# A change to a kernel

A Trainium2 kernel in Tile. Each change is traced through the code before it is run; then its result is given, and at the end why.

## The reference

~~~python
import math
import jax, jax.numpy as jnp
from jax import lax
import numpy as np
D_MODEL = 2048
BATCH = 1
SEQ = 1024
DEPTH = 1
D_MIX = D_MODEL
POOL_WIDTH = D_MIX // 2
SSM_WIDTH = D_MIX - POOL_WIDTH
POOL_WINDOWS = (2, 4, 8, 16)
N_POOL_GROUPS = len(POOL_WINDOWS)
POOL_GROUP = POOL_WIDTH // N_POOL_GROUPS
SSM_GROUP = 16
N_SSM_GROUPS = SSM_WIDTH // SSM_GROUP
SSM_STATE = 64
PLE_DIM = 256
EPS = 1e-6
DT_MIN = 1e-3
DT_MAX = 1e-1
A_RE_MAX = -1e-4
kernel_name = "hybrid_pool_s5_parallel_heads"
def rmsnorm(x, gain):
    x32 = x.astype(jnp.float32)
    y = x32 * lax.rsqrt(jnp.mean(x32 * x32, axis=-1, keepdims=True) + EPS)
    return (y * gain.astype(jnp.float32)).astype(x.dtype)
def pool_mixer(u, w_pool, pool_scale):
    B, L, _ = u.shape
    ug = u.astype(jnp.float32).reshape(B, L, N_POOL_GROUPS, POOL_GROUP)
    t = jnp.arange(L)
    outs = []
    for g, w in enumerate(POOL_WINDOWS):
        v = ug[:, :, g]
        cs = jnp.cumsum(v, axis=1)
        lagged = jnp.pad(cs, ((0, 0), (w, 0), (0, 0)))[:, :L]
        count = jnp.minimum(t + 1, w).astype(jnp.float32)[None, :, None]
        outs.append((cs - lagged) / count - v)
    pooled = jnp.stack(outs, axis=2)
    mixed = jnp.einsum('blgc,gcd->blgd', pooled, w_pool.astype(jnp.float32))
    out = mixed.reshape(B, L, POOL_WIDTH) * pool_scale.astype(jnp.float32)
    return out.astype(u.dtype)
def _scan_combine(e1, e2):
    ar1, ai1, br1, bi1 = e1
    ar2, ai2, br2, bi2 = e2
    ar = ar2 * ar1 - ai2 * ai1
    ai = ar2 * ai1 + ai2 * ar1
    br = ar2 * br1 - ai2 * bi1 + br2
    bi = ar2 * bi1 + ai2 * br1 + bi2
    return (ar, ai, br, bi)
def ssm_mixer(u, a_re, a_im, log_dt, b_re, b_im, c_re, c_im, d_skip, w_glu):
    B, L, _ = u.shape
    f32 = jnp.float32
    u32 = u.astype(f32).reshape(B, L, N_SSM_GROUPS, SSM_GROUP)
    lam_re = jnp.minimum(a_re.astype(f32), A_RE_MAX)
    lam_im = a_im.astype(f32)
    dt = jnp.exp(log_dt.astype(f32))[:, None]
    mag = jnp.exp(lam_re * dt)
    ang = lam_im * dt
    ab_re = mag * jnp.cos(ang)
    ab_im = mag * jnp.sin(ang)
    den = lam_re * lam_re + lam_im * lam_im
    n_re = ab_re - 1.0
    n_im = ab_im
    q_re = (n_re * lam_re + n_im * lam_im) / den
    q_im = (n_im * lam_re - n_re * lam_im) / den
    br = b_re.astype(f32)
    bi = b_im.astype(f32)
    bb_re = q_re[..., None] * br - q_im[..., None] * bi
    bb_im = q_re[..., None] * bi + q_im[..., None] * br
    bu_re = jnp.einsum('blgc,gnc->blgn', u32, bb_re)
    bu_im = jnp.einsum('blgc,gnc->blgn', u32, bb_im)
    shp = (1, L, N_SSM_GROUPS, SSM_STATE)
    a_re_t = jnp.broadcast_to(ab_re[None, None], shp)
    a_im_t = jnp.broadcast_to(ab_im[None, None], shp)
    _, _, s_re, s_im = lax.associative_scan(
        _scan_combine, (a_re_t, a_im_t, bu_re, bu_im), axis=1)
    y = (jnp.einsum('blgn,gcn->blgc', s_re, c_re.astype(f32))
         - jnp.einsum('blgn,gcn->blgc', s_im, c_im.astype(f32))
         + d_skip.astype(f32).reshape(N_SSM_GROUPS, SSM_GROUP) * u32)
    y = y.reshape(B, L, SSM_WIDTH)
    g = jax.nn.gelu(y)
    hg = g @ w_glu.astype(f32)
    out = hg[..., :SSM_WIDTH] * jax.nn.sigmoid(hg[..., SSM_WIDTH:])
    return out.astype(u.dtype)
def setup_inputs(seed: int = 0) -> dict:
    key = jax.random.key(seed)
    ks = jax.random.split(key, 20)
    f32 = jnp.float32
    n = lambda k, shape, s: jax.random.normal(k, shape, f32) * s
    x = jax.random.normal(ks[0], (BATCH, SEQ, D_MODEL), f32)
    p = jax.random.normal(ks[1], (DEPTH, BATCH, SEQ, PLE_DIM), f32)
    norm_gain = 1.0 + n(ks[2], (DEPTH, D_MODEL), 0.02)
    w_in = n(ks[3], (DEPTH, D_MODEL, 2 * D_MIX), D_MODEL ** -0.5)
    w_pool = n(ks[4], (DEPTH, N_POOL_GROUPS, POOL_GROUP, POOL_GROUP), POOL_GROUP ** -0.5)
    pool_scale = 1.0 + n(ks[5], (DEPTH, POOL_WIDTH), 0.02)
    a_re = -0.5 + n(ks[6], (DEPTH, N_SSM_GROUPS, SSM_STATE), 0.01)
    a_im = (math.pi * jnp.arange(SSM_STATE, dtype=f32))[None, None, :] + n(
        ks[7], (DEPTH, N_SSM_GROUPS, SSM_STATE), 0.01)
    log_dt = jax.random.uniform(ks[8], (DEPTH, N_SSM_GROUPS), f32,
                                math.log(DT_MIN), math.log(DT_MAX))
    b_scale = (2.0 * SSM_GROUP) ** -0.5
    b_re = n(ks[9], (DEPTH, N_SSM_GROUPS, SSM_STATE, SSM_GROUP), b_scale)
    b_im = n(ks[10], (DEPTH, N_SSM_GROUPS, SSM_STATE, SSM_GROUP), b_scale)
    c_scale = SSM_STATE ** -0.5
    c_re = n(ks[11], (DEPTH, N_SSM_GROUPS, SSM_GROUP, SSM_STATE), c_scale)
    c_im = n(ks[12], (DEPTH, N_SSM_GROUPS, SSM_GROUP, SSM_STATE), c_scale)
    d_skip = n(ks[13], (DEPTH, SSM_WIDTH), 1.0)
    w_glu = n(ks[14], (DEPTH, SSM_WIDTH, 2 * SSM_WIDTH), SSM_WIDTH ** -0.5)
    w_out = n(ks[15], (DEPTH, D_MIX, D_MODEL), D_MIX ** -0.5)
    w_ple = n(ks[16], (DEPTH, PLE_DIM, D_MODEL), PLE_DIM ** -0.5)
    w_ple_gate = n(ks[17], (DEPTH, D_MODEL, D_MODEL), D_MODEL ** -0.5)
    final_gain = 1.0 + n(ks[18], (D_MODEL,), 0.02)
    return {"x": x, "p": p, "norm_gain": norm_gain, "w_in": w_in, "w_pool": w_pool,
            "pool_scale": pool_scale, "a_re": a_re, "a_im": a_im, "log_dt": log_dt,
            "b_re": b_re, "b_im": b_im, "c_re": c_re, "c_im": c_im, "d_skip": d_skip,
            "w_glu": w_glu, "w_out": w_out, "w_ple": w_ple, "w_ple_gate": w_ple_gate,
            "final_gain": final_gain}
def reference(x, p, norm_gain, w_in, w_pool, pool_scale, a_re, a_im, log_dt, b_re, b_im,
              c_re, c_im, d_skip, w_glu, w_out, w_ple, w_ple_gate, final_gain):
    h = x
    for i in range(DEPTH):
        hn = rmsnorm(h, norm_gain[i])
        proj = hn @ w_in[i]
        pool_in = proj[..., :POOL_WIDTH]
        pool_gate = proj[..., POOL_WIDTH:2 * POOL_WIDTH]
        ssm_in = proj[..., 2 * POOL_WIDTH:2 * POOL_WIDTH + SSM_WIDTH]
        ssm_gate = proj[..., 2 * POOL_WIDTH + SSM_WIDTH:]
        ya = pool_mixer(pool_in, w_pool[i], pool_scale[i]) * jax.nn.silu(pool_gate)
        yb = ssm_mixer(ssm_in, a_re[i], a_im[i], log_dt[i], b_re[i], b_im[i],
                       c_re[i], c_im[i], d_skip[i], w_glu[i]) * jax.nn.silu(ssm_gate)
        h = h + jnp.concatenate([ya, yb], axis=-1) @ w_out[i]
        h = h + (p[i] @ w_ple[i]) * jax.nn.sigmoid(h @ w_ple_gate[i])
    return rmsnorm(h, final_gain)
_drawn_inputs = setup_inputs
def setup_inputs(seed=0):
    import zlib
    import numpy as np
    out = dict(_drawn_inputs(seed))
    spreads = {}
    factors = {'norm_gain': 5.666,
     'pool_scale': 22.026,
     'a_re': 64.0,
     'a_im': 41.92,
     'log_dt': 42.184,
     'b_re': 58.896,
     'b_im': 58.88,
     'c_re': 59.28,
     'c_im': 58.264,
     'final_gain': 8.054,
     'p': 7.946,
     'w_ple': 7.938,
     'w_ple_gate': 8.0}
    for name, (base, spread) in spreads.items():
        noise = np.random.default_rng([zlib.crc32(name.encode()), seed]).standard_normal(out[name].shape)
        drawn = base * np.exp(spread * noise) if base else spread * noise
        out[name] = __import__('jax').numpy.asarray(drawn.astype(out[name].dtype))
    for name, factor in factors.items():
        out[name] = (out[name] * factor).astype(out[name].dtype)
    return out
~~~

## The kernel

This version passes the check below. Parts that the changes do not touch are left out, as marked.

~~~python
from contextlib import ExitStack
import concourse.bass as bass
import concourse.tile as tile
from concourse import mybir
from concourse._compat import with_exitstack
from concourse.masks import make_identity
F32 = mybir.dt.float32
F32R = mybir.dt.float32r
I32 = mybir.dt.int32
AF = mybir.ActivationFunctionType
ALU = mybir.AluOpType
PSUM = bass.MemoryType.PSUM
DRAM = bass.MemoryType.DRAM
P = 128
L = 1024
HT = 512
D = 2048
KD = D // P
W = 1024
KW = W // P
G = 64
N = 64
C = 16
T = 8
NC = L // T
EPS = 1e-6
A_RE_MAX = -1e-4
MAGIC = 12582912.0
NAW = 4
LW = 1
S0 = 40
X0, X1, X2 = 4, 6, 12
NW = 6
@with_exitstack
def hybrid_trunk(ctx: ExitStack, tc: tile.TileContext, x, p, norm_gain, w_in, w_pool, pool_scale,
# ... lines 36 to 52 left out
    cst = ctx.enter_context(tc.tile_pool(name="cst", bufs=1))
    s_p = ctx.enter_context(tc.tile_pool(name="s_p", bufs=32))
    q_p = ctx.enter_context(tc.tile_pool(name="q_p", bufs=2))
    r_p = ctx.enter_context(tc.tile_pool(name="r_p", bufs=3))
    w_p = ctx.enter_context(tc.tile_pool(name="w_p", bufs=NW))
    st_p = ctx.enter_context(tc.tile_pool(name="st_p", bufs=11))
    mm_p = ctx.enter_context(tc.tile_pool(name="mm_p", bufs=4, space=PSUM))
    aux_p = ctx.enter_context(tc.tile_pool(name="aux_p", bufs=4, space=PSUM))
    dr = ctx.enter_context(tc.tile_pool(name="dr", bufs=1, space=DRAM))
    ctx.enter_context(tc.manual_schedule())
    xT_d = dr.tile([D, L], F32, name="xT_d")
    u_d = dr.tile([W, T, NC], F32, name="u_d")
    g_d = dr.tile([W, T, NC], F32, name="g_d")
    sg_d = dr.tile([W, L], F32, name="sg_d")
    pg_d = dr.tile([W, L], F32, name="pg_d")
    ya_d = dr.tile([W, L], F32, name="ya_d")
    yb_d = dr.tile([W, L], F32, name="yb_d")
    cm_d = dr.tile([5, 4, 4 * P, HT], F32, name="cm_d")
    e_d = dr.tile([3 * HT, L], F32, name="e_d")
    en_d = dr.tile([L, HT], F32, name="en_d")
    ps_d = dr.tile([3 * HT, L], F32, name="ps_d")
    wl_d = dr.tile([D, HT], F32, name="wl_d")
    z_d = dr.tile([3 * HT, L], F32, name="z_d")
    gq_d = dr.tile([W, L], F32, name="gq_d")
    B_d = dr.tile([P, G, P], F32, name="B_d")
    L_d = dr.tile([P, G, P], F32, name="L_d")
    K_d = dr.tile([G * C * P + P], F32, name="K_d")
    def st(dt=F32, shape=(P, HT), name="st"):
        return st_p.tile(list(shape), dt, tag="st", name=name)
    def slot(name):
        return s_p.tile([P, 2, HT], F32R, tag="S", name=name)
    def aux(name="aux"):
        return aux_p.tile([P, HT], F32, tag="aux", name=name)
    def f(ap):
        return ap.bitcast(F32)
    def tt(eng, o, a, b, op):
        eng.tensor_tensor(out=o, in0=a, in1=b, op=op)
    def ts(eng, o, a, s1, op0, s2=None, op1=None):
        if op1 is None:
            eng.tensor_scalar(out=o, in0=a, scalar1=s1, scalar2=None, op0=op0)
        else:
            eng.tensor_scalar(out=o, in0=a, scalar1=s1, scalar2=s2, op0=op0, op1=op1)
    def stt(o, a, s, b, op0, op1):
        dve.scalar_tensor_tensor(out=o, in0=a, scalar=s, in1=b, op0=op0, op1=op1)
    ident = cst.tile([P, P], F32, name="ident")
    make_identity(nc, ident)
    ones = cst.tile([P, P], F32, name="ones")
    dve.memset(ones, 1.0)
    inv = cst.tile([P, 16], F32, name="inv")
    for i in range(16):
        pool.memset(inv[:, i:i + 1], 1.0 / (i + 1))
    sgn = cst.tile([P, 2], F32, name="sgn")
# ... lines 105 to 108 left out
    mhalf = cst.tile([P, 4], F32, name="mhalf")
    pool.memset(mhalf, -0.5)
    AR = cst.tile([P, 64], F32, name="AR")
    AI = cst.tile([P, 64], F32, name="AI")
    AR2 = cst.tile([P, 64], F32, name="AR2")
    AI2 = cst.tile([P, 64], F32, name="AI2")
    tA = cst.tile([P, 64], F32, name="tA")
    tB = cst.tile([P, 64], F32, name="tB")
    dT = cst.tile([64, 16], F32, name="dT")
    same = cst.tile([64, C], F32, name="same")
    parT = cst.tile([P, 24], F32, name="parT")
    mask = cst.tile([P, T], F32, name="mask")
# ... lines 121 to 124 left out
    rstd = cst.tile([P, L], F32, tag="rs", name="rstd")
    ssq = cst.tile([P, 2, 4, 9], F32, name="ssq")
    rs4 = cst.tile([P, 2, 4], F32, name="rs4")
    chunks = []
    steps = []
    def chunk(ap, nk):
        chunks.append({"ap": ap, "nk": nk, "raw": None, "last": None})
        return len(chunks) - 1
    def step(ch, kk, mats, pre=(), post=()):
        chunks[ch]["last"] = len(steps)
        steps.append({"ch": ch, "kk": kk, "mats": mats, "pre": list(pre), "post": list(post),
                      "w": None, "nw": 1, "dur": 1.28 * len(mats)})
    def wide_step(ch, mats, post=()):
        if ch is not None:
            chunks[ch]["last"] = len(steps)
        steps.append({"ch": ch, "kk": None, "mats": mats, "pre": [], "post": list(post),
                      "w": None, "nw": 0 if ch is None else 2, "dur": 0.64 * len(mats)})
    acts = {}
    banks = {}
    bg = []
    clock = [0.0, 0.0]
    late = []
    def store(o, i, n=1):
        late.append([n, o, i])
    def emit_stores(every=False):
        for e in list(late):
            e[0] -= 1
            if e[0] < 0 or every:
                late.remove(e)
                sp.dma_start(out=e[1], in_=e[2])
    def load(c):
        ch = chunks[c]
        ch["raw"] = r_p.tile([P, 4, P], F32, tag="raw", name="raw")
        o = ch["raw"][:, 0:ch["nk"]]
        if len(ch["ap"].shape) == 2:
            o = o.rearrange("p a c -> p (a c)")
        sp.dma_start(out=o, in_=ch["ap"])
    def split(s):
        sd = steps[s]
        if sd["ch"] is None and sd["kk"] is None:
            return
        if sd["kk"] == "s":
            src = sd["src"]()
            w = [w_p.tile([P, 2, 2, P], F32R, tag="w", name="w").rearrange(
                "p a b c -> p (a b) c") for _ in range(2)]
            act.copy(out=w[0], in_=src)
            tt(dve, w[1], src, f(w[0]), ALU.subtract)
            sd["w"] = w
            return
        if sd["kk"] is None:
            raw = chunks[sd["ch"]]["raw"].rearrange("p a c -> p (a c)")
            sd["w"] = split_wide(raw)
            return
        raw = chunks[sd["ch"]]["raw"][:, sd["kk"]:sd["kk"] + 2]
        w = w_p.tile([P, 2, 2, P], F32R, tag="w", name="w")
        act.copy(out=w[:, 0], in_=raw)
        tt(dve, w[:, 1], raw, f(w[:, 0]), ALU.subtract)
        sd["w"] = w
    def split_wide(raw):
        hi, lo = (w_p.tile([P, 2, 2, P], F32R, tag="w", name="w").rearrange(
            "p a b c -> p (a b c)") for _ in range(2))
        act.copy(out=hi, in_=raw)
        tt(dve, lo, raw, f(hi), ALU.subtract)
        return hi, lo
    def run_mats(s):
        sd = steps[s]
        w = sd["w"]
        if sd["kk"] == "s":
# ... lines 193 to 202 left out
            return
        if sd["kk"] is None:
            for key, new, ak, cols, wk, start, stop, *part in sd["mats"]:
                part = part[0] if part else slice(0, HT)
                if start:
                    banks[key] = new()
                hi, lo = w or acts[wk]
                a = acts[ak]
                for j, (ai, b) in enumerate(((0, hi), (0, lo), (1, hi))):
                    pe.matmul(out=banks[key][:, part], lhsT=a[:, ai, cols], rhs=b[:, part],
                              start=start and j == 0, stop=stop and j == 2)
            return
        for key, ks, start, stop in sd["mats"]:
            if start:
                banks[key] = mm_p.tile([P, HT], F32, tag="mm", name="mm")
        for i in range(2):
            for j, (wi, ai) in enumerate(((0, 0), (0, 1), (1, 0))):
                for key, ks, start, stop in sd["mats"]:
                    a = acts[ks[i]]
                    pe.matmul(out=banks[key], lhsT=w[:, wi, i], rhs=a[:, ai],
                              start=start and i == 0 and j == 0, stop=stop and i == 1 and j == 2)
    SA = 4
    state = {"split": 0, "load": 0}
    def emit_loads():
        while state["load"] < len(chunks):
            c = state["load"]
            if c >= 3 and chunks[c - 3]["last"] >= state["split"]:
                return
            load(c)
            state["load"] += 1
    def emit(s):
        emit_loads()
        emit_stores()
        while (state["split"] <= min(s + SA, len(steps) - 1)
               and sum(d["nw"] for d in steps[s:state["split"] + 1]) <= NW):
            ch = steps[state["split"]]["ch"]
            if ch is not None and ch >= state["load"]:
                emit_loads()
                if ch >= state["load"]:
                    break
            split(state["split"])
            state["split"] += 1
        sd = steps[s]
        for fn in sd["pre"]:
            fn()
        while clock[1] <= clock[0]:
            for g in list(bg):
                if next(g, "end") == "end":
                    bg.remove(g)
            clock[1] += 2.56
        run_mats(s)
        clock[0] += sd["dur"]
        for fn in sd["post"]:
            fn()
        sd["w"] = None
    def block(wap, ks, halves, akey, bkey, post):
        n = len(ks)
        for c0 in range(0, n, 4):
            nk = min(4, n - c0)
            ch = chunk(wap[:, c0:c0 + nk], nk)
            for kk in range(0, nk, 2):
                k = c0 + kk
                mats = [((bkey, h), [(akey(ks[k + i]), h) for i in range(2)], k == 0, k + 2 == n)
                        for h in halves]
                last = k + 2 == n
                step(ch, kk, mats, post=[(lambda h=h: post(h)) for h in halves] if last else ())
    def mm():
        return mm_p.tile([P, HT], F32, tag="mm", name="mm")
    PRODS = ("11", "12", "s2", "s3", "s1", "s4", "22")
    def unit_load(u, w, ks, c1, c2):
        u["raw"] = q_p.tile([P, 2, 4, 2, 256], F32, tag="Q", name="wq")
        for kh in range(2):
            k0 = ks + 4 * kh
            if c2 == c1 + 256:
                sp.dma_start(out=u["raw"][:, kh].rearrange("p k n c -> p k (n c)"),
                             in_=w[:, k0:k0 + 4, c1:c1 + 512])
            else:
                for n, c in enumerate((c1, c2)):
                    sp.dma_start(out=u["raw"][:, kh, :, n], in_=w[:, k0:k0 + 4, c:c + 256])
    def unit(u, name, slab, post):
        def quad(kh, n):
            return u["raw"][:, kh, :, n]
        def sums(i):
            if i == 2:
                u["t3"] = s_p.tile([P, 4, 256], F32, tag="S", name="t3")
                tt(dve, u["t3"], quad(1, 1), quad(0, 1), ALU.subtract)
            elif i == 3:
                tt(dve, quad(0, 1), quad(0, 1), quad(0, 0), ALU.subtract)
            elif i == 4:
                tt(dve, quad(0, 0), quad(0, 0), u["t3"], ALU.add)
            elif i == 8:
                tt(dve, quad(1, 0), quad(1, 0), quad(0, 0), ALU.subtract)
        wq = {"11": lambda: quad(0, 0), "12": lambda: quad(1, 0), "s2": lambda: quad(0, 0),
              "s3": lambda: u["t3"], "s1": lambda: quad(0, 1), "s4": lambda: quad(1, 1),
              "22": lambda: quad(1, 0)}
        bank = {"11": "a", "12": "f", "s2": "a", "s3": "e", "s1": "a", "s4": "a", "22": "e"}
        new = {"11": mm, "12": mm, "s3": aux}
        s0 = len(steps)
        for i, prod in enumerate(PRODS):
            for b in range(2):
                def src(prod=prod, b=b, i=2 * i + b):
                    sums(i)
                    return wq[prod]()[:, :, b * P:(b + 1) * P]
                steps.append({"ch": None, "kk": "s", "src": src, "pre": [], "w": None, "nw": 2,
                              "mats": ((name, bank[prod], b), new.get(prod), slab, prod, None),
                              "post": [lambda prod=prod, b=b: post(prod, b)], "dur": 2.72})
        return s0
    cmt = {}
    def pair(src, i, h):
        return src[i * P:(i + 1) * P, h * HT:(h + 1) * HT]
    def sums_load(j, src, kp, pr_):
        q = [s_p.tile([P, 2, HT], F32, tag="S", name="cq") for _ in range(2)]
        cmt["q", j, kp] = q
        for h in range(2):
            for i in range(2):
                sp.dma_start(out=q[h][:, i], in_=pair(src, pr_[i], h))
    def sums_make(j, kp):
        q = cmt.pop(("q", j, kp))
        a11, a12, a21, a22 = q[0][:, 0], q[0][:, 1], q[1][:, 0], q[1][:, 1]
        s1 = st(name="cs")
        tt(dve, s1, a21, a22, ALU.add)
        tt(dve, a21, a11, a21, ALU.subtract)
        tt(dve, a11, s1, a11, ALU.subtract)
        tt(dve, a12, a12, a11, ALU.subtract)
        for i, t in enumerate((s1, a11, a21, a12)):
            store(cm_d[j, i, kp * P:(kp + 1) * P], t, 2)
    def comb_load(j, src, prod, kp, pr_):
        sl = cmt[j, prod, kp] = slot("cb")
        if prod[0] == "s":
            i = cm_d[j, int(prod[1]) - 1, kp * P:(kp + 1) * P]
        else:
            i = pair(src, pr_[int(prod[1]) - 1], int(prod[0]) - 1)
        sp.dma_start(out=f(sl[:, 1]), in_=i)
    def comb_split(slab, j, prod, kp):
        sl = cmt.pop((j, prod, kp))
        acts[slab, prod, kp] = sl
        act.copy(out=sl[:, 0], in_=f(sl[:, 1]))
        tt(dve, sl[:, 1], f(sl[:, 1]), f(sl[:, 0]), ALU.subtract)
    xq = {}
    def x_load(h, j, half=None):
        def ld(o, c, n):
            sp.dma_start(out=o, in_=x[h * HT:(h + 1) * HT, c:c + n].rearrange(
                "(t q) c -> q t c", q=P))
# ... lines 346 to 350 left out
        if h:
            t = s_p.tile([P, 4, 256], F32, tag="S", name="xs")
        else:
            if j % 4 == 0 and not half:
                xq["t"] = q_p.tile([P, 4, 4, 256], F32, tag="Q", name="xq")
            t = xq["t"][:, j % 4]
        xq[h, j] = [t[:, :, 0:P], t[:, :, P:]]
        xq["w", h, j] = t
        if half is None:
            ld(t, j * 256, 256)
        else:
            ld(xq[h, j][half], j * 256 + half * P, P)
    def x_proc(h, j, ds=(0, 1)):
        for d in ds:
            xr = xq[h, j][d]
            k = 2 * j + d
            b = aux()
            for i in range(4):
                pe.transpose(b[:, i * P:(i + 1) * P], xr[:, i], ident)
# ... lines 370 to 373 left out
            ts(dve, sl[:, 0], xt, parT[:, k:k + 1], ALU.mult)
            stt(sl[:, 1], xt, parT[:, k:k + 1], f(sl[:, 0]), ALU.mult, ALU.subtract)
            store(xT_d[k * P:(k + 1) * P, h * HT:(h + 1) * HT], xt, 2)
    def x_sq(h, j):
        junk = st(name="junk")
# ... lines 379 to 389 left out
    def x_rstd_a(h):
        dve.tensor_reduce(out=rs4[:, h], in_=ssq[:, h, :, 0:8 + h], axis=mybir.AxisListType.X, op=ALU.add)
        ts(dve, rs4[:, h], rs4[:, h], 1.0 / D, ALU.mult, EPS, ALU.add)
        tt(pool, rs4[:, h], rs4[:, h], mhalf, ALU.pow)
    def x_rstd_d(h):
        dg = st(name="dg")
        for i in range(4):
            ts(dve, dg[:, i * P:(i + 1) * P], ident, rs4[:, h, i:i + 1], ALU.mult)
        xq["dg", h] = dg
    def x_rstd_b(h):
        b = aux()
        dg = xq.pop(("dg", h))
        for i in range(4):
            pe.matmul(out=b[:, i * P:(i + 1) * P], lhsT=ones, rhs=dg[:, i * P:(i + 1) * P],
                      start=True, stop=True)
        act.copy(out=rstd[:, h * HT:(h + 1) * HT], in_=b)
    def rs(h):
        return rstd[:, h * HT:(h + 1) * HT]
    def u_post(mb):
        def post(h):
            o = st(name="u")
            b = banks.pop((("u", mb), h))
            tt(dve, o.rearrange("p (t k) -> p k t", t=T), b.rearrange("p (k t) -> p k t", t=T),
               rs(h).rearrange("p (k t) -> p k t", t=T), ALU.mult)
            store(u_d[mb * P:(mb + 1) * P, :, h * 64:(h + 1) * 64],
                  o.rearrange("p (t k) -> p t k", t=T))
        return post
    held = []
    def gate_post(nm, mb, dst):
        def post(h):
            b = banks.pop(((nm, mb), h))
            tt(dve, b, b, rs(h), ALU.mult)
            s = st(name="gs")
            act.activation(out=s, in_=b, func=AF.Sigmoid)
            held.append((s, b))
            if h:
                for i in range(2):
                    s, b = held.pop(0)
                    tt(dve, s, s, b, ALU.mult)
                    store(dst[mb * P:(mb + 1) * P, i * HT:(i + 1) * HT], s, 2)
        return post
    def hn_key(k):
        return ("hn", k)
    ALLK = list(range(KD))
    def in_cols(col):
        return w_in[:, :, col * P:(col + 1) * P]
    def u_raw(mb):
        o = xq["u", mb] = st(name="u")
        dve.tensor_copy(out=o.rearrange("p (t k) -> p t k", t=T),
                        in_=banks.pop((("u", mb), 0)).rearrange("p (k t) -> p t k", t=T))
    def u_scale(mb):
        o = xq.pop(("u", mb))
        ov = o.rearrange("p (t k) -> p t k", t=T)
        tt(dve, ov, ov, rs(0).rearrange("p (k t) -> p t k", t=T), ALU.mult)
        store(u_d[mb * P:(mb + 1) * P, :, 0:64], ov)
    NH = 4
# ... lines 446 to 462 left out
    for (h, j), at in first.items():
        at = max(1, at - X1)
# ... lines 465 to 470 left out
        at = first[h, 7] - 4
# ... lines 472 to 474 left out
    for mb in range(NH):
        steps[max(first[1, 0], first[0, 7] - X1 + 8) + mb]["pre"].append(lambda mb=mb: u_scale(mb))
    for mb in range(NH, KW):
        block(in_cols(16 + mb), ALLK, (0, 1), hn_key, ("u", mb), u_post(mb))
    pr = {}
    def wait(n):
        for _ in range(n):
            yield
    def both(*gens):
        gens = list(gens)
        while gens:
            gens = [g for g in gens if next(g, "end") != "end"]
            yield
    def ss_prep():
        qa = q_p.tile([P, 4096], F32, tag="Q", name="qa")
        qb = q_p.tile([P, 4096], F32, tag="Q", name="qb")
        PR = qa[:, 0:576].rearrange("p (i g) -> p i g", i=9)
        PI = qa[:, 576:1152].rearrange("p (i g) -> p i g", i=9)
# ... lines 493 to 602 left out
        def bc(v):
            return v.unsqueeze(2).to_broadcast([P, G, C])
# ... lines 605 to 617 left out
    def bc4(v, g0):
        return v[:, g0:g0 + 4].unsqueeze(2).to_broadcast([P, 4, T, C])
    def pw(v, g0, i0):
        return v[:, i0:i0 + T, g0:g0 + 4].rearrange("p i g -> p g i").unsqueeze(3).to_broadcast(
            [P, 4, T, C])
    def bi4(v, g0):
        return v[:, g0:g0 + 4].unsqueeze(3).to_broadcast([P, 4, C, T])
    def pi4(v, g0):
        return v[:, g0:g0 + 4].unsqueeze(2).to_broadcast([P, 4, C, T])
# ... lines 627 to 738 left out
    V = {}
    def u_rows(dst, g0):
        sp.dma_start(out=dst.rearrange("p (g k) -> p g k", g=4),
                     in_=u_d.rearrange("(g c) t k -> (c t) g k", c=C)[:, g0:g0 + 4])
    def ss_v():
        for i in range(2):
            V[i] = q_p.tile([P, 64, 64], F32, tag="Q", name="V")
        tiles = {}
        def ld(g0):
            if g0 < G:
                bt = st(name="vb")
                ut = st(name="vu")
                sp.dma_start(out=bt.rearrange("p (g m) -> p g m", g=4), in_=B_d[:, g0:g0 + 4])
                u_rows(ut, g0)
                tiles[g0] = bt, ut
# ... lines 754 to 777 left out
    def cmul(eng, cur, prev, ar, ai, t1, t2):
        tt(eng, t1, prev, ar, ALU.mult)
        n = len(prev.shape)
        a, b = ("p (r c) -> p r c", 1) if n == 2 else ("p k (r c) -> p k r c", 2)
        sw = prev.rearrange(a, r=2)
        sw = sw[:, ::-1] if n == 2 else sw[:, :, ::-1]
        tt(eng, t2.rearrange(a, r=2), sw, ai.rearrange(a, r=2), ALU.mult)
        tt(eng, cur, cur, t1, ALU.add)
        tt(eng, cur, cur, t2, ALU.add)
    def bulk(cur, prev):
        n = cur.shape[1]
        t1 = st(name="t1")[:, 0:n * 64].rearrange("p (k c) -> p k c", c=64)
        t2 = st(name="t2")[:, 0:n * 64].rearrange("p (k c) -> p k c", c=64)
        cmul(dve, cur, prev, AR.unsqueeze(1).to_broadcast([P, n, 64]),
             AI.unsqueeze(1).to_broadcast([P, n, 64]), t1, t2)
# ... lines 793 to 821 left out
        def ld(g0):
            if g0 >= G:
                return
            ttl, ut, lt = (st(name=nm) for nm in ("yt", "yu", "yl"))
            kr = K_d[g0 * C * P:]
            sp.dma_start(out=ttl.rearrange("p (g m) -> p g m", g=4),
                         in_=bass.AP(tensor=kr.tensor, offset=kr.offset,
                                     ap=[[C, P], [C * P, 4], [1, P]]))
            u_rows(ut, g0)
            sp.dma_start(out=lt.rearrange("p (g m) -> p g m", g=4), in_=L_d[:, g0:g0 + 4])
            tiles[g0] = [lt, ttl, ut]
        def mask_t(g0):
            if g0 >= G:
                return
            tm = st(name="ytm")
            tt(pool, tm.rearrange("p (g c i) -> p g i c", g=4, i=T),
               tiles[g0][1].rearrange("p (g i c) -> p g i c", g=4, i=T),
               mask.unsqueeze(1).unsqueeze(3).to_broadcast([P, 4, T, C]), ALU.mult)
            tiles[g0][1] = tm
# ... lines 841 to 894 left out
    def ssm():
        yield from ss_prep()
        yield from both(ss_b(), ss_l())
        yield
        yield from ss_v()
        y = ss_y()
        for i, _ in enumerate(ss_scan()):
            if i in (31, 34):
                next(y)
            yield
        yield from y
        bg_ssm.clear()
    steps[S0]["pre"].append(lambda: bg.append(ssm()))
    for mb in range(KW):
        block(in_cols(24 + mb), ALLK, (0, 1), hn_key, ("sg", mb), gate_post("sg", mb, sg_d))
    for mb in range(KW):
        block(in_cols(8 + mb), ALLK, (0, 1), hn_key, ("pg", mb), gate_post("pg", mb, pg_d))
    pw_t = {}
    def pool_start(gi):
        pw_t["f", gi] = q_p.tile([P, 4, L], F32, tag="Q", name="pf")
    def v_post(mb):
        def post(h):
            if ("f", mb // 2) not in pw_t:
                pool_start(mb // 2)
            b = banks.pop((("pi", mb), h))
            v = pw_t["f", mb // 2][:, mb % 2, h * HT:(h + 1) * HT]
            tt(dve, v, b, rs(h), ALU.mult)
        return post
    def pool_win(gi, m):
# ... lines 924 to 946 left out
        if m == 0:
            pw_t["r", gi] = q_p.tile([P, 2, 2, L], F32R, tag="Q", name="pd")
# ... lines 949 to 956 left out
    def pg_load(mb):
        for h in range(2):
            pgt[mb, h] = st(name="pgt")
            sp.dma_start(out=pgt[mb, h], in_=pg_d[mb * P:(mb + 1) * P, h * HT:(h + 1) * HT])
    def ya_post(mb):
        def post(h):
            b = banks.pop((("pm", mb), h))
            g = pgt.pop((mb, h))
            stt(g, b, parT[:, 16 + mb:17 + mb], g, ALU.mult, ALU.mult)
            store(ya_d[mb * P:(mb + 1) * P, h * HT:(h + 1) * HT], g)
        return post
    def in_block(mb, halves=(0, 1)):
        block(in_cols(mb), ALLK, halves, hn_key, ("pi", mb), v_post(mb))
        if 1 in halves:
            steps[-1]["post"].append(lambda: bg.append(pool_win(mb // 2, mb % 2)))
    def pool_mm(gi):
        for m in range(2):
            mb = 2 * gi + m
            s0 = len(steps)
            wv = w_pool[gi].rearrange("(k q) c -> q k c", q=P)[:, :, m * P:(m + 1) * P]
            block(wv, [2 * gi, 2 * gi + 1], (0, 1), lambda k: ("pd", k), ("pm", mb), ya_post(mb))
            steps[s0 - 1]["pre"].append(lambda mb=mb: pg_load(mb))
# ... lines 979 to 994 left out
    i_last1 = len(steps)
    ygt = {}
    def g_load(kp, h):
        for i in range(2):
            t = ygt["r", i] = st(name="gt")
            sp.dma_start(out=t.rearrange("p (t k) -> p t k", t=T),
                         in_=g_d[(kp + 4 * i) * P:(kp + 4 * i + 1) * P, :, h * 64:(h + 1) * 64])
    def g_turn(kp, h):
        assert not bg_ssm
        for i in range(2):
            t = ygt.pop(("r", i)).rearrange("p (t k) -> p t k", t=T)[:, ::-1]
            q = ygt["q", h, i] = st(name="gq")
            act.copy(out=q.rearrange("p (k t) -> p k t", t=T), in_=t.rearrange("p t k -> p k t"))
            if (h, i) != (1, 0):
                store(pair(gq_d, kp + 4 * i, h), q, 0)
        if h:
            s1 = ygt["s1"] = st(name="cs")
            tt(dve, s1, ygt["q", 1, 0], ygt["q", 1, 1], ALU.add)
            del ygt["q", 1, 1]
            return
        s1, a11, a12, a21 = ygt.pop("s1"), *(ygt.pop(("q", *k)) for k in ((0, 0), (0, 1), (1, 0)))
        s2, s4 = (st(name="cs") for _ in range(2))
        tt(dve, s2, s1, a11, ALU.subtract)
        tt(dve, a21, a11, a21, ALU.subtract)
        tt(dve, s4, a12, s2, ALU.subtract)
        for i, t in enumerate((s1, s2, a21, s4)):
            store(cm_d[2, i, kp * P:(kp + 1) * P], t, 1)
    def sg_load(mb, h):
        ygt["sg", mb, h] = st(name="sgt")
        sp.dma_start(out=ygt["sg", mb, h], in_=pair(sg_d, mb, h))
    def glu_post(j):
        def post(prod, b):
            name = ("g", j)
            mb = 2 * j + b
            if prod in ("11", "s2", "s3"):
                k = {"11": ("a", 0, "a"), "s2": ("a", 1, "a"), "s3": ("b", 1, "e")}[prod]
                t = ygt[k[0], mb, k[1]] = st(name="t" + k[0])
                act.copy(out=t, in_=banks[name, k[2], b])
            elif prod == "12":
                t = ygt["a", mb, 0]
                tt(dve, t, banks[name, "f", b], t, ALU.add)
                tt(dve, t, t, ygt.pop(("sg", mb, 0)), ALU.mult)
            elif prod == "s1":
                t = ygt["b", mb, 1]
                tt(dve, t, banks[name, "a", b], t, ALU.add)
                act.activation(out=t, in_=t, func=AF.Sigmoid)
                tt(dve, t, t, ygt.pop(("sg", mb, 1)), ALU.mult)
            elif prod == "s4":
                s = st(name="sb")
                act.activation(out=s, in_=banks[name, "a", b], func=AF.Sigmoid)
                t = ygt.pop(("a", mb, 0))
                tt(dve, t, t, s, ALU.mult)
                store(pair(yb_d, mb, 0), t)
            elif prod == "22":
                t = ygt.pop(("a", mb, 1))
                tt(dve, t, banks[name, "e", b], t, ALU.add)
                tt(dve, t, t, ygt.pop(("b", mb, 1)), ALU.mult)
                store(pair(yb_d, mb, 1), t)
        return post
    hl = {}
    def p_load(k, h):
        hl["p", k, h] = st(name="pl")
        sp.dma_start(out=hl["p", k, h].rearrange("q (t c) -> q t c", t=4),
                     in_=p[h * HT:(h + 1) * HT, k * P:(k + 1) * P].rearrange(
                         "(t q) c -> q t c", q=P))
    def p_proc(k, h):
        t = hl.pop(("p", k, h))
        b = aux()
        for i in range(4):
            pe.transpose(b[:, i * P:(i + 1) * P], t[:, i * P:(i + 1) * P], ident)
        sl = slot("p")
        acts[("p", k), h] = sl
        act.copy(out=sl[:, 0], in_=b)
        tt(dve, sl[:, 1], b, f(sl[:, 0]), ALU.subtract)
    def e_post(m):
        def post(h):
            t = st(name="et")
            act.copy(out=t, in_=banks.pop((("em", m), h)))
            store(pair(e_d, m, h), t)
        return post
    def en_post(h, tb):
        t = st(name="et")
        act.copy(out=t, in_=banks.pop(("en", h, tb)))
        store(en_d[h * HT + tb * P:h * HT + (tb + 1) * P], t)
    def tok(tb):
        return slice(tb * P, (tb + 1) * P)
    def p_key(k):
        return ("p", k)
    assert len(steps) == i_last1
    for m in range(12):
        if m == 8:
            pool_mm(1)
        block(w_ple[:, :, m * P:(m + 1) * P], [0, 1], (0, 1), p_key, ("em", m), e_post(m))
    for h in range(2):
        for k in range(2):
            wide_step(chunk(w_ple[:, k, 3 * HT:], 4),
                      [(("en", h, tb), mm, (("p", k), h), tok(tb), None, k == 0, k == 1)
                       for tb in range(4)],
                      post=[lambda tb=tb, h=h: en_post(h, tb) for tb in range(4)] if k else ())
    for i in range(4):
        steps[i_last0 - 6 + 3 * i]["pre"].append(lambda i=i: p_load(i % 2, i // 2))
        steps[i_last0 + 1 + 3 * i]["pre"].append(lambda i=i: p_proc(i % 2, i // 2))
    i_glu = len(steps)
    gu = []
    for j in range(4):
        u = {}
        s0 = unit(u, ("g", j), ("g", 0), glu_post(j))
        gu.append((u, s0))
        for b in range(2):
            for at, h in ((1, 0), (7, 1)):
                steps[s0 + at + b]["pre"].append(lambda mb=2 * j + b, h=h: sg_load(mb, h))
    for i, at in enumerate((i_glu - 6, i_glu - 1, gu[1][1] + 2, gu[2][1] + 2)):
        steps[at]["pre"].append(lambda u=gu[i][0], i=i: unit_load(
            u, w_glu, 0, 256 * i, W + 256 * i))
    for i in range(8):
        at = i_g + 5 * i
# ... lines 1111 to 1113 left out
    def o_post(n, cg):
        def post(prod, b):
            name = ("o", n, cg)
            def add(c, h, t):
                pool.dma_start(out=pair(xT_d, 4 * cg + 2 * c + b, h), in_=t, accum_op=ALU.add)
            if prod in ("11", "s2", "s3", "s4"):
                k, c, h = {"11": ("a", 0, 0), "s2": ("a", 0, 1), "s3": ("e", 1, 1),
                           "s4": ("a", 1, 0)}[prod]
                t = ot[c, h, b] = st(name="ot")
                act.copy(out=t, in_=banks[name, k, b])
                if prod == "s4":
                    add(c, h, ot.pop((c, h, b)))
                return
            k, c, h = {"12": ("f", 0, 0), "s1": ("a", 1, 1), "22": ("e", 0, 1)}[prod]
            t = ot.pop((c, h, b))
            tt(dve, t, banks[name, k, b], t, ALU.add)
            add(c, h, t)
# ... lines 1131 to 1137 left out
    i_c = units[0][1]
    zt = {}
    def z_load(src, mb, h, key):
        zt[key, mb, h] = st(name="z" + key)
        sp.dma_start(out=zt[key, mb, h], in_=pair(src, mb, h))
    def gate_out(n, mb, h, t):
        if n == 0:
            store(pair(ps_d, mb, h), t)
            return
        act.activation(out=t, in_=t, func=AF.Sigmoid)
        tt(dve, t, t, zt.pop(("e", mb, h)), ALU.mult)
        pool.dma_start(out=pair(z_d, mb, h), in_=t, accum_op=ALU.add)
    def n_post(n, cg):
        def post(prod, b):
            name = ("n", n, cg)
            k, c, h, first, last = {
                "11": ("a", 0, 0, 1, 0), "12": ("f", 0, 0, 0, 1), "s2": ("a", 0, 1, 1, 0),
                "s3": ("e", 1, 1, 1, 0), "s1": ("a", 1, 1, 0, 1), "s4": ("a", 1, 0, 1, 1),
                "22": ("e", 0, 1, 0, 1)}[prod]
            mb = 4 * cg + 2 * c + b
            if first and n == 0:
                t = zt["s", mb, h] = st(name="zs")
                act.copy(out=t, in_=banks[name, k, b])
            else:
                t = zt["s", mb, h]
                tt(dve, t, banks[name, k, b], t, ALU.add)
            if last:
                gate_out(n, mb, h, zt.pop(("s", mb, h)))
        return post
    for n in range(2):
# ... lines 1168 to 1179 left out
    for cg in range(3):
        steps[units[5 + cg][1] + 8]["pre"].append(lambda cg=cg: sp.dma_start(
            out=z_d[cg * HT:(cg + 1) * HT], in_=xT_d[cg * HT:(cg + 1) * HT]))
    i_d = len(steps)
    for i, (u, s0) in enumerate(units):
        at = (units[i - 1] if i else gu[3])[1] + 2
        ul = ((w_out, 8 * (i // 4), 512 * (i % 4)) if i < 8 else
              (w_ple_gate, 8 * ((i - 8) // 3), 512 * ((i - 8) % 3)))
        steps[at]["pre"].append(lambda u=u, ul=ul: unit_load(u, *ul, ul[2] + 256))
    prs = [(kp, kp + 4) for kp in range(4)]
    srcs = {0: ya_d, 1: yb_d, 2: gq_d, 3: xT_d[0:W], 4: xT_d[W:]}
    for j, s0, d in ((0, gu[1][1], 6), (1, i_c, 7), (3, units[6][1] - 3, 4), (4, units[8][1], 6)):
        for kp in range(4):
            at = s0 + 4 + d * kp
            steps[at]["pre"].append(lambda j=j, kp=kp: sums_load(j, srcs[j], kp, prs[kp]))
            steps[at + 5]["pre"].append(lambda j=j, kp=kp: sums_make(j, kp))
    slabs = {0: ("y", 0), 1: ("y", 1), 2: ("g", 0), 3: ("h", 0), 4: ("h", 1)}
    for j, s0 in ((0, gu[3][1]), (1, units[3][1]), (2, None), (3, units[7][1]),
                  (4, units[10][1])):
        for i, prod in enumerate(PRODS):
            for kp in range(4):
                n = 4 * i + kp
                if s0 is not None:
                    at = s0 + 2 * i + 4 + kp // 2
                elif n < 12:
                    at = i_last0 + 5 + n
                else:
                    at = i_last1 + 2 + (n - 12)
                steps[at - 2]["pre"].append(lambda j=j, prod=prod, kp=kp: comb_load(
                    j, srcs[j], prod, kp, prs[kp]))
                steps[at + (j == 2)]["pre"].append(lambda j=j, prod=prod, kp=kp: comb_split(
                    slabs[j], j, prod, kp))
    fin = {}
    o4 = cst.tile([P, 2, 4], F32, name="o4")
    NB = L // P
    GW = HT
    def fg_load():
        t = cst.tile([P, L], F32, tag="rs", name="fg")
        sp.dma_start(out=t, in_=final_gain[0:L].partition_broadcast(P))
        t2 = s_p.tile([P, 2, GW], F32, tag="S", name="fg")
        fin["fg"] = [t[:, 0:GW], t[:, GW:], t2[:, 0], t2[:, 1]]
        for i in range(2):
            sp.dma_start(out=fin["fg"][2 + i],
                         in_=final_gain[L + i * GW:L + (i + 1) * GW].partition_broadcast(P))
    def wl_load(k):
        fin["wl", k] = slot("wl")
        sp.dma_start(out=f(fin["wl", k][:, 1]), in_=wl_d[k * P:(k + 1) * P])
    def wl_split(k):
        sl = fin.pop(("wl", k))
        acts["wl", k] = sl[:, 0], sl[:, 1]
        act.copy(out=sl[:, 0], in_=f(sl[:, 1]))
        tt(dve, sl[:, 1], f(sl[:, 1]), f(sl[:, 0]), ALU.subtract)
    def rows4(src, g, tb):
        return src[4 * g * P:4 * (g + 1) * P, tok(tb)].rearrange("(k q) t -> q k t", q=P)
    def h_load(tb, g):
        fin["h", tb, g] = slot("h")
        sp.dma_start(out=f(fin["h", tb, g][:, 1]).rearrange("p (k t) -> p k t", k=4),
                     in_=rows4(xT_d, g, tb))
    def h_split(tb, g):
        sl = fin.pop(("h", tb, g))
        for i in range(4):
            acts["h", tb, 4 * g + i] = sl[:, :, i * P:(i + 1) * P]
        act.copy(out=sl[:, 0], in_=f(sl[:, 1]))
        tt(dve, sl[:, 1], f(sl[:, 1]), f(sl[:, 0]), ALU.subtract)
    def zn_load(tb, g):
        if tb == 0 and g != 2:
            fin["z", tb, g] = r_p.tile([P, 4, P], F32, tag="raw", name="raw").rearrange(
                "p a c -> p (a c)")
        else:
            fin["z", tb, g] = st(name="zn")
        sp.dma_start(out=fin["z", tb, g].rearrange("p (k t) -> p k t", k=4),
                     in_=rows4(xT_d if g == 3 else z_d, g, tb))
    def en_load(tb):
        fin["en", tb] = st(name="en")
        sp.dma_start(out=fin["en", tb], in_=en_d[tok(tb)])
    def nat(tb):
        if ("nat", tb // 2) not in fin:
            fin["nat", tb // 2] = q_p.tile([P, 2, D], F32, tag="Q", name="nat")
        return fin["nat", tb // 2][:, tb % 2]
    def sq_of(tb):
        return ssq[:, tb // 4, tb % 4]
    def z_turn(tb, g):
        z = fin.pop(("z", tb, g))
        b = aux("bk")
        for i in range(4):
            pe.transpose(b[:, i * P:(i + 1) * P], z[:, i * P:(i + 1) * P], ident)
        if g == 3:
            fin["hb", tb] = b
            return
        act.activation(out=z, in_=b, func=AF.Square, accum_out=sq_of(tb)[:, g:g + 1])
        tt(dve, nat(tb)[:, g * GW:(g + 1) * GW], b, fin["fg"][g], ALU.mult)
    def join(tb, part=slice(0, GW)):
        if part.start == 0:
            fin["s", tb] = st(name="sig")
        s = fin["s", tb][:, part]
        act.activation(out=s, in_=banks.pop(("dg", tb, part.start))[:, part], func=AF.Sigmoid)
        tt(dve, s, s, fin["en", tb][:, part], ALU.mult)
        o = nat(tb)[:, 3 * GW + part.start:3 * GW + part.stop]
        tt(dve, o, fin["hb", tb][:, part], s, ALU.add)
        c = 3 + part.start // 256
        act.activation(out=s, in_=o, func=AF.Square, accum_out=sq_of(tb)[:, c:c + 1])
    def final(tb):
        n = nat(tb)
        r = o4[:, tb // 4, tb % 4:tb % 4 + 1]
        dve.tensor_reduce(out=r, in_=sq_of(tb)[:, 0:4], axis=mybir.AxisListType.X, op=ALU.add)
        ts(dve, r, r, 1.0 / D, ALU.mult, EPS, ALU.add)
        tt(pool, r, r, mhalf[:, 0:1], ALU.pow)
        o = n[:, 3 * GW:]
        stt(o, o, r, fin["fg"][3], ALU.mult, ALU.mult)
        act.activation(out=n[:, 0:2 * GW], in_=n[:, 0:2 * GW], func=AF.Identity, scale=r)
        o = n[:, 2 * GW:3 * GW]
        ts(dve, o, o, r, ALU.mult)
        store(out[tok(tb)], n)
    def last_part(i):
        tb = NB - 1
# ... lines 1295 to 1313 left out
    for tb in range(NB):
        i_t.append(len(steps))
        for part in ([slice(0, HT)] if tb < NB - 1 else [slice(0, 256), slice(256, HT)]):
# ... lines 1317 to 1324 left out
        at = s_l + 4 + 2 * (k // 4) + k % 4 // 2
# ... lines 1326 to 1330 left out
    for tb in range(NB):
# ... lines 1332 to 1371 left out
    def rest():
        b0 = aux()
        pe.transpose(b0[:, 0:8], psc, ident[0:8, 0:8])
        pe.transpose(b0[:, 8:16], mk, ident[0:T, 0:T])
        dve.tensor_copy(out=parT[:, 16:24], in_=b0[:, 0:8])
        dve.tensor_copy(out=mask, in_=b0[:, 8:16])
        b1 = aux()
        pe.transpose(b1[0:64, 0:16], dsk, ident[0:16, 0:16])
        dve.tensor_copy(out=dT, in_=b1[0:64, 0:16])
        dve.tensor_reduce(out=same, in_=ident[0:64, 0:64].rearrange("p (g c) -> p c g", c=C),
                          axis=mybir.AxisListType.X, op=ALU.add)
# ... lines 1383 to 1387 left out
_INS = ["x", "p", "norm_gain", "w_in", "w_pool", "pool_scale", "a_re", "a_im", "log_dt", "b_re",
        "b_im", "c_re", "c_im", "d_skip", "w_glu", "w_out", "w_ple", "w_ple_gate", "final_gain"]
_OUTS = [((1, 1024, 2048), "float32")]
def kernel(**inputs):
# ... lines 1392 to 1398 left out
    for name in _INS:
        a = _np.ascontiguousarray(inputs[name])
        arrays[f"in_{name}_dram"] = a
        args.append(nc.dram_tensor(f"in_{name}_dram", a.shape, _mybir.dt.from_np(a.dtype),
                                   kind="ExternalInput").ap())
    for i, (shape, dtype) in enumerate(_OUTS):
        dt = _mybir.dt.from_np(_np.dtype(dtype))
        args.append(nc.dram_tensor(f"out_{i}_dram", shape, dt, kind="ExternalOutput").ap())
# ... lines 1407 to 1412 left out
~~~

## The check

Each version is built for the chip and then run in the instruction-level simulator with its race detector on. The run must end, and the outputs must be finite and agree with the reference within bounds. A version can fail by a data race, a semaphore race, a deadlock, NaN or inf, wrong values, a read of memory that it has not written, or a refusal by the build. The simulator fills memory that was never written with NaN and refuses most reads of bytes that still belong to an earlier tile. Tile gives a tile its slot at its first write; tiles of one tag take their slots in the order in which the code first writes them, while other ready work may be reordered; a deadlock over slots is found when the kernel is built.

## Change 1, to the kernel above

~~~diff
--- before.py
+++ after.py
@@ -144,6 +144,7 @@
     bg = []
     clock = [0.0, 0.0]
     late = []
+    next_step = []
     def store(o, i, n=1):
         late.append([n, o, i])
     def emit_stores(every=False):
@@ -245,6 +246,9 @@
         sd = steps[s]
         for fn in sd["pre"]:
             fn()
+        for fn in next_step:
+            fn()
+        next_step.clear()
         while clock[1] <= clock[0]:
             for g in list(bg):
                 if next(g, "end") == "end":
@@ -316,16 +320,22 @@
         for h in range(2):
             for i in range(2):
                 sp.dma_start(out=q[h][:, i], in_=pair(src, pr_[i], h))
-    def sums_make(j, kp):
-        q = cmt.pop(("q", j, kp))
-        a11, a12, a21, a22 = q[0][:, 0], q[0][:, 1], q[1][:, 0], q[1][:, 1]
-        s1 = st(name="cs")
-        tt(dve, s1, a21, a22, ALU.add)
-        tt(dve, a21, a11, a21, ALU.subtract)
+    def sums_make(j, kp, part):
+        def out(i, t):
+            store(cm_d[j, i, kp * P:(kp + 1) * P], t, 2)
+        if part == 0:
+            q = cmt["q", j, kp]
+            s1 = cmt["s1", j, kp] = st(name="cs")
+            tt(dve, s1, q[1][:, 0], q[1][:, 1], ALU.add)
+            tt(dve, q[1][:, 0], q[0][:, 0], q[1][:, 0], ALU.subtract)
+            out(2, q[1][:, 0])
+            return
+        q, s1 = cmt.pop(("q", j, kp)), cmt.pop(("s1", j, kp))
+        a11, a12 = q[0][:, 0], q[0][:, 1]
         tt(dve, a11, s1, a11, ALU.subtract)
         tt(dve, a12, a12, a11, ALU.subtract)
-        for i, t in enumerate((s1, a11, a21, a12)):
-            store(cm_d[j, i, kp * P:(kp + 1) * P], t, 2)
+        for i, t in ((0, s1), (1, a11), (3, a12)):
+            out(i, t)
     def comb_load(j, src, prod, kp, pr_):
         sl = cmt[j, prod, kp] = slot("cb")
         if prod[0] == "s":
@@ -1038,13 +1048,15 @@
                 t = ygt["b", mb, 1]
                 tt(dve, t, banks[name, "a", b], t, ALU.add)
                 act.activation(out=t, in_=t, func=AF.Sigmoid)
-                tt(dve, t, t, ygt.pop(("sg", mb, 1)), ALU.mult)
+                next_step.append(lambda: tt(dve, t, t, ygt.pop(("sg", mb, 1)), ALU.mult))
             elif prod == "s4":
                 s = st(name="sb")
                 act.activation(out=s, in_=banks[name, "a", b], func=AF.Sigmoid)
-                t = ygt.pop(("a", mb, 0))
-                tt(dve, t, t, s, ALU.mult)
-                store(pair(yb_d, mb, 0), t)
+                def gated():
+                    t = ygt.pop(("a", mb, 0))
+                    tt(dve, t, t, s, ALU.mult)
+                    store(pair(yb_d, mb, 0), t)
+                next_step.append(gated)
             elif prod == "22":
                 t = ygt.pop(("a", mb, 1))
                 tt(dve, t, banks[name, "e", b], t, ALU.add)
@@ -1088,7 +1100,7 @@
     for h in range(2):
         for k in range(2):
             wide_step(chunk(w_ple[:, k, 3 * HT:], 4),
-                      [(("en", h, tb), mm, (("p", k), h), tok(tb), None, k == 0, k == 1)
+                      [(("en", h, tb), aux if tb // 2 else mm, (("p", k), h), tok(tb), None, k == 0, k == 1)
                        for tb in range(4)],
                       post=[lambda tb=tb, h=h: en_post(h, tb) for tb in range(4)] if k else ())
     for i in range(4):
@@ -1145,8 +1157,10 @@
             store(pair(ps_d, mb, h), t)
             return
         act.activation(out=t, in_=t, func=AF.Sigmoid)
-        tt(dve, t, t, zt.pop(("e", mb, h)), ALU.mult)
-        pool.dma_start(out=pair(z_d, mb, h), in_=t, accum_op=ALU.add)
+        def gated():
+            tt(dve, t, t, zt.pop(("e", mb, h)), ALU.mult)
+            pool.dma_start(out=pair(z_d, mb, h), in_=t, accum_op=ALU.add)
+        next_step.append(gated)
     def n_post(n, cg):
         def post(prod, b):
             name = ("n", n, cg)
@@ -1192,7 +1206,9 @@
         for kp in range(4):
             at = s0 + 4 + d * kp
             steps[at]["pre"].append(lambda j=j, kp=kp: sums_load(j, srcs[j], kp, prs[kp]))
-            steps[at + 5]["pre"].append(lambda j=j, kp=kp: sums_make(j, kp))
+            for part in range(2):
+                steps[at + 5 + part]["pre"].append(
+                    lambda j=j, kp=kp, part=part: sums_make(j, kp, part))
     slabs = {0: ("y", 0), 1: ("y", 1), 2: ("g", 0), 3: ("h", 0), 4: ("h", 1)}
     for j, s0 in ((0, gu[3][1]), (1, units[3][1]), (2, None), (3, units[7][1]),
                   (4, units[10][1])):
@@ -1207,7 +1223,7 @@
                     at = i_last1 + 2 + (n - 12)
                 steps[at - 2]["pre"].append(lambda j=j, prod=prod, kp=kp: comb_load(
                     j, srcs[j], prod, kp, prs[kp]))
-                steps[at + (j == 2)]["pre"].append(lambda j=j, prod=prod, kp=kp: comb_split(
+                steps[at + 3]["pre"].append(lambda j=j, prod=prod, kp=kp: comb_split(
                     slabs[j], j, prod, kp))
     fin = {}
     o4 = cst.tile([P, 2, 4], F32, name="o4")
~~~

### Trace

1. The hunks in order.
   - `next_step` is a list that `emit` runs after the `pre` functions and before `run_mats`, then clears.
   - `sums_make` is split in two. Part 0 writes `s1` and `q[1][:, 0]` and stores `cm_d[j, 2]`. Part 1 writes `a11` and `a12` and stores `cm_d[j, 0]`, `[j, 1]` and `[j, 3]`. Tags S and st are touched.
   - `glu_post` moves the `tt` of "s1", and the `tt` and store of "s4", to the next step (st tiles, `yb_d`).
   - The `en` wide steps take `aux` banks for tb 2 and 3 (PSUM).
   - `gate_out` moves its `tt` and accumulating DMA into `z_d` to the next step.
   - The two parts of `sums_make` are scheduled at `at + 5` and `at + 6`.
   - `comb_split` moves from `at + (j == 2)` to `at + 3`.

2. Closures of `next_step`. In "s1" the lambda holds `t` and `mb` of one `post` call, and that call assigns `t` no more. In "s4", `gated` makes its own `t` and holds `s`, `mb` from the call. In `gate_out`, `t` is a parameter that the inner function only reads. None of the callbacks appends to the list while it is walked. The last unit is followed by the token-block steps, so the last callback also runs. Names are sound.

3. Arithmetic of `sums_make`. Part 0 computes s1 = a21 + a22, then a21 = a11 − a21. `a11` is not changed before part 1, which forms a11 = s1 − a11 and a12 = a12 − a11. The values equal the old ones. The `cm_d` indices are 0 for s1, 1 for a11, 2 for a21 and 3 for a12, as before. Both `cmt` keys are set in part 0 or at the load, before part 1 pops them.

4. PSUM of the `en` steps. Each half opens two `mm` and two `aux` tiles, each one bank of [128, 512] fp32, and closes them at k = 1. `en_post` copies them with ScalarE, which the Trainium skill allows to read PSUM. Two halves need at most 4 of the 4 `aux` banks. The change frees `mm` banks; it closes.

5. Are the splits still ahead of their matmuls? For j = 0, s0 = gu[3], product i is split at s0 + 2i + 4 + kp//2 + 3, at most s0 + 2i + 8. Unit 0 uses it at s0 + 14 + 2i. For j = 2 the last (n = 27) has at = i_last1 + 17 and is split at i_last1 + 20. `i_glu` is i_last1 + 12 + 2 + 4 = i_last1 + 18, and product "22" runs from i_glu + 12. Closed for both.

6. st pressure in a glu unit. At step 11 there live two each of `ta0`, `ta1` and `tb`, up to two `sb` and one or two `cs`: at most 10 of 11. No cycle is seen there.

7. When do the stores of part 1 leave? `store(..., 2)` appends a count of 2. `emit_stores` runs at the start of `emit`, before the pre functions, and issues when the count falls below 0. An entry made in the pre of step q goes 1 at q+1, 0 at q+2, −1 at q+3, so it is issued at q+3. The old `sums_make` at at+5 therefore stored at at+8. Part 0 keeps at+8, and part 1 now stores at at+9.

8. Does every `comb_load` of a sum still follow its store? A load is in the pre of step s0 + 2i + 4 + kp//2 − 2.
   - j = 0: kp = 3 has at = gu1 + 22, and part 1 stores at gu1 + 31 = gu3 + 3. The load of "s2" (i = 2), kp 3, is at gu3 + 7. Ahead.
   - j = 1: kp = 3 has at = u0 + 25, and part 1 stores at u0 + 34. The loads start after units[3] = u0 + 42. Ahead.
   - j = 4: kp = 3 has at = u8 + 22, and part 1 stores at u8 + 31. The loads start after units[10] = u8 + 28: "s2", kp 3 is at u10 + 7 = u8 + 35. Ahead.
   - j = 3 has the short spacing `d` = 4 and s0 = units[6][1] − 3. kp = 0 has at = u6 + 1, so part 1 stores at u6 + 10. kp = 2 has at = u6 + 9 and stores at u6 + 18 = u7 + 4, before its load at u7 + 6 or later. kp = 3 has at = u6 − 3 + 4 + 12 = u6 + 13.

9. j = 3, kp = 3 in full. A unit appends 7 × 2 = 14 steps, so u7 = u6 + 14 where units follow each other. Part 0 is in the pre of u6 + 18 = u7 + 4 and part 1 in the pre of u7 + 5. Part 1's entries count 1 at u7 + 6, 0 at u7 + 7, and are issued at u7 + 8. The load of "s2", kp 3, has at = u7 + 4 + 4 + 1 = u7 + 9, so `comb_load` stands in the pre of u7 + 7. It reads `cm_d[3, 1, 384:512]`, the a11 tile. Before the change the store was issued by `emit_stores` at u7 + 7, ahead of the pre functions of the same step, with nothing to spare. Now the load is written one step ahead of the store.

10. Could a dependency or a second writer close this? The only writer of `cm_d[3, 1, 384:512]` is that store. Tile orders accesses as the code emits them: the load comes first, so the edge drawn makes the store wait for the load, not the reverse. `cm_d` is one DRAM tile with an own plane for j = 3, so no earlier data lies there. The bytes were never written, and the simulator holds NaN in them. `comb_split` copies them into slab ("h", 0), which units[8] multiplies.

11. Other places. `s3` for j = 3 reads index 2, stored by part 0 at u7 + 7, and its load for kp 3 is at u7 + 9; "s1" and "s4" load later still. The delayed accumulation into `z_d` ends one step later, and the steps of `zn_load` are left out, so nothing is concluded. S slots are held one step longer by `q[0]`, which delays loads without a cycle found.

12. Weighing: the read of `cm_d[3, 1, 384:512]` ahead of its only write holds on every schedule, since it follows from emission order. It is expected to show as a read of unwritten memory, whose NaN would otherwise spread through the gate products to the output. The `z_d` order is only possible. The forecast is the unwritten read, with NaN as the nearest alternative name.

Verdict before the run: it reads memory that it has not written, or goes out of bounds (chance of passing: 4 in 100).

### Result

The version produced NaN or inf.

~~~text
NonfiniteError: cm_d_90 has 65536 nan elements, 100%
~~~

## Trying a fix

Steps 9 and 10 found it. The message's 65536 NaN elements are 128 × 512, all of cm_d[3, 1, 384:512]. The part 1 store must precede that load. Shortening its delay by one step restores the old margin and leaves DVE work, load and the split halves in place.

~~~diff
--- before.py
+++ after.py
@@ -323,5 +323,5 @@
     def sums_make(j, kp, part):
         def out(i, t):
-            store(cm_d[j, i, kp * P:(kp + 1) * P], t, 2)
+            store(cm_d[j, i, kp * P:(kp + 1) * P], t, 2 - part)
         if part == 0:
             q = cmt["q", j, kp]
~~~

Part 1, made in the pre of u7 + 5, gets count 1 and leaves in emit_stores at u7 + 7, before that step's load. Part 0 also leaves there. The j = 0, 1 and 4 stores have several steps to spare. No tile or slot is added, and tiles are released no later. The remaining risk is the delayed accumulation into z_d, whose zn_load steps are left out and whose fault the NaN could have hidden. A pass is the likelier result. Chance of passing: 85 in 100.

The patched version passed the check.

The pass confirms that issuing part 1's store at u7 + 7 suffices; the patched version was not run on a chip. The patch cures the order and keeps the split, giving up one step of store delay for j = 0, 1 and 4 too, where none was needed. "all of cm_d[3, 1, 384:512]" is an inference: the message names no slice. Unit spacing and the `zn_load` worry rest on left-out lines. The delayed `z_d` hunk was not tested alone.

## Why change 1 failed

The code's emission order decides: a `comb_load` of a sum must be emitted after the `store` that writes its slice. In the original, part 1's work stood at `at + 5`, so its store left in the same step as the tightest load. Only the call of `emit_stores()` ahead of the `pre` functions kept the two in order.

The fault would be real on a chip too (not run): the load would fetch whatever DRAM held, and the units that use slab ("h", 0), from unit 8 on, would multiply it.

The trace in hindsight. The forecast named the right read but not the class reported: step 12 and the verdict expected a read of unwritten memory, and the run gave NaN or inf, which step 12 held only as the nearest alternative. Steps 9 and 10 decided it. Steps 5, 8 and 9 assume that units follow one another, on lines left out; the pass, which came from issuing part 1's stores one step earlier, agrees with that. The patched version keeps the delayed `z_d` accumulation, the moved `comb_split` and the `aux` banks, so what steps 4, 5 and 6 found, and the `z_d` doubt of step 11, are settled for the check of the whole version, not for a chip. The longer hold of `q[0]` in step 11 is gone from the patched version, whose part 1 stores at `at + 8` again. Change 1 itself, which had that hold, got past the build, where a deadlock over slots is found.

To carry over. When work that feeds a delayed `store` is moved, or the delay or the load is changed, recompute for every j and kp the step at which `emit_stores` issues it against the step of the first `comb_load` of that slice. The slice with the smallest margin decides, and the same step is still in order, because `emit_stores` runs before the `pre` functions.
